# A change to a kernel

A Trainium2 kernel in Tile. Each change is traced through the code before it is run; then its result is given, and at the end why.

## The inputs

From the reference program:

~~~python
D_MODEL = 2048
BATCH = 1
SEQ = 256
DEPTH = 1
DEC_BATCH = 8
DEC_SEQ = 4
PAST_LEN = 2048
PAGE_SIZE = 128
N_META = 16
D_FF = 256 * ((8 * D_MODEL // 3 + 255) // 256)
W_POOL = D_MODEL // 2
W_SSM = D_MODEL // 2
POOL_WINDOWS = (2, 4, 8, 16)
N_POOL_GROUPS = len(POOL_WINDOWS)
POOL_GW = W_POOL // N_POOL_GROUPS
POOL_HIST = max(POOL_WINDOWS) - 1
SSM_GS = 16
N_SSM_GROUPS = W_SSM // SSM_GS
SSM_STATE = 64
W_IN = W_POOL + W_SSM + 2 * D_MODEL
RMS_EPS = 1e-6
kernel_name = "gated_pool_s5_macaron_decoder_step"
~~~

The reference program's inputs, by name, type and shape:

~~~text
x_prompt: float32 [1, 256, 2048]
x_sample: float32 [8, 4, 2048]
state_pool: float32 [1, 8, 15, 1024]
state_ssm_re: float32 [1, 8, 64, 64]
state_ssm_im: float32 [1, 8, 64, 64]
meta_tokens: float32 [16, 2048]
norm_ffn1: float32 [1, 2048]
ffn1_w_gate: float32 [1, 2048, 5632]
ffn1_w_up: float32 [1, 2048, 5632]
ffn1_w_down: float32 [1, 5632, 2048]
norm_mix: float32 [1, 2048]
w_in: float32 [1, 2048, 6144]
b_gate: float32 [1, 4096]
pool_w: float32 [1, 4, 256, 256]
pool_scale: float32 [1, 1024]
ssm_lambda_re: float32 [1, 64, 64]
ssm_lambda_im: float32 [1, 64, 64]
ssm_log_dt: float32 [1, 64]
ssm_b_re: float32 [1, 64, 64, 16]
ssm_b_im: float32 [1, 64, 64, 16]
ssm_c_re: float32 [1, 64, 16, 64]
ssm_c_im: float32 [1, 64, 16, 64]
ssm_d: float32 [1, 1024]
glu_w: float32 [1, 1024, 1024]
glu_b: float32 [1, 1024]
w_branch_a: float32 [1, 1024, 2048]
w_branch_b: float32 [1, 1024, 2048]
w_out: float32 [1, 2048, 2048]
norm_ffn2: float32 [1, 2048]
ffn2_w_gate: float32 [1, 2048, 5632]
ffn2_w_up: float32 [1, 2048, 5632]
ffn2_w_down: float32 [1, 5632, 2048]
final_norm: float32 [2048]
~~~

## The kernel

This version passes the check below. Parts that the changes do not touch are left out, as marked.

~~~python
import math
from contextlib import ExitStack
import concourse.bass as bass
import concourse.tile as tile
from concourse import mybir
from concourse.masks import make_identity
from concourse._compat import with_exitstack
F32 = mybir.dt.float32
F32R = mybir.dt.float32r
I32 = mybir.dt.int32
AF = mybir.ActivationFunctionType
ALU = mybir.AluOpType
PSUM = bass.MemoryType.PSUM
DRAM = bass.MemoryType.DRAM
P = 128
D = 2048
KD = D // P
DFF = 5632
NF = DFF // P
NMETA = 16
NPR = 256
NB = 8
NS = 4
NT = NMETA + NPR + NB * NS
NL = NT - NMETA
S0 = NMETA + NPR
EPS = 1e-6
FC = 4
KC = 4
AHEAD = 1
RAW = 4
SETRATE = 1.25
MIXRATE = 2.2
WP = 1024
KW = WP // P
HIST = 15
WINDOWS = (2, 4, 8, 16)
NJ = 32
JB = 2
NA = S0 // 16
NTV = 16 + NA
PAUSE = 2
FILL = 3
LAG = 6
BUFS = 6
KUFS = 6
MAGIC = 12582912.0
RSQRT_BITS = 1597463007.0 - 2147483648.0
TOK = [(0, 128), (128, 128), (256, 48)]
VROWS = {"norm_ffn1": (0, 16), "norm_mix": (16, 16), "norm_ffn2": (32, 16), "final_norm": (48, 16),
# ... lines 51 to 68 left out
def nm(g, s):
    g.uid += 1
    return f"{s}_{g.uid}"
def weight_order():
    def cols(name, c0, kd):
        return [(name, k0, KC, c0) for k0 in range(0, kd, KC)]
    def ffn_order(i):
        out = []
        down = lambda c: [(f"ffn{i}_w_down", c * FC, FC, q * 256) for q in range(8)]
        for p in range(NF // 2):
            out += cols(f"ffn{i}_w_gate", p * 256, KD) + cols(f"ffn{i}_w_up", p * 256, KD)
            if p >= 3 and p % 2 == 1:
                out += down((p - 3) // 2)
        return out + down(NF // FC - 1)
# ... lines 83 to 99 left out
class Weights:
    def __init__(self, g, pool):
        self.g, self.pool = g, pool
        self.order = weight_order()
        self.raw, self.parts = {}, {}
        self.loaded = self.nhi = self.nlo = self.used = 0
    def load(self):
        if self.loaded >= len(self.order):
            return
        g, i = self.g, self.loaded
        name, k0, kk, c0 = self.order[i]
        if name == "pool_w":
            src = g.I[name][0].rearrange("g (k p) c -> p (g k) c", p=P)[:, k0:k0 + kk]
        else:
            src = g.I[name][0][k0 * P:(k0 + kk) * P, c0:c0 + 256].rearrange("(k p) c -> p k c", p=P)
        self.raw[i] = self.pool.tile([P, KC, 256], F32, tag="raw", name=nm(g, "raw"), bufs=RAW)
        g.nc.sync.dma_start(self.raw[i], src)
        self.loaded += 1
    def high(self):
        i = self.nhi
        if i < len(self.order):
            hi = self.pool.tile([P, KC, 256], F32R, tag="whi", name=nm(self.g, "whi"), bufs=AHEAD + 2)
            self.g.nc.scalar.copy(hi, self.raw[i])
            self.parts[i] = hi
            self.nhi += 1
    def low(self):
        i = self.nlo
        if i < len(self.order):
            raw, hi = self.raw.pop(i), self.parts[i]
            lo = self.pool.tile([P, KC, 256], F32R, tag="wlo", name=nm(self.g, "wlo"), bufs=AHEAD + 2)
            self.g.nc.vector.tensor_tensor(lo, raw, hi.bitcast(F32), ALU.subtract)
            self.parts[i] = hi, lo
            self.nlo += 1
    def take(self, *key):
        i = self.used
        assert self.order[i] == key and self.nlo > i, (self.order[i], key)
        self.used += 1
        return self.parts.pop(i)
def setup(ctx, tc, I):
    g = Ctx()
    nc = tc.nc
    g.tc, g.nc, g.I = tc, nc, I
    g.uid = 0
    g.side, g.rate, g.owed, g.post, g.paused = None, 0, 0.0, [], False
    g.dram = ctx.enter_context(tc.tile_pool(name="dram", bufs=1, space=DRAM))
    g.const = ctx.enter_context(tc.tile_pool(name="const", bufs=1))
    g.w = Weights(g, ctx.enter_context(tc.tile_pool(name="wpool", bufs=2)))
    g.act = ctx.enter_context(tc.tile_pool(name="act", bufs=1))
    g.parts = {"X": (g.act, 2 * KD)}
    g.psum = ctx.enter_context(tc.tile_pool(name="psum", bufs=5, space=PSUM))
    g.psaux = ctx.enter_context(tc.tile_pool(name="psaux", bufs=3, space=PSUM))
    g.ident = g.const.tile([P, P], F32, name="ident")
    make_identity(nc, g.ident)
    g.ones = g.const.tile([P, P], F32, name="ones")
    nc.vector.memset(g.ones, 1.0)
    g.vec = g.const.tile([P, 120], F32, name="vec")
    g.hc = g.const.tile([P, NT + NTV + 2], F32, name="hc")
    g.isc = g.dram.tile([32, JB, NT], F32R, name="isc")
    return g
def load_vectors(g, pool):
    nc, I = g.nc, g.I
    vr = pool.tile([P, P], F32, name="vr")
    for name, (r0, n) in VROWS.items():
        src = I[name] if name == "final_norm" else I[name][0]
        nc.gpsimd.dma_start(vr[r0:r0 + n], src.rearrange("(k p) -> k p", p=P))
    nc.gpsimd.dma_start(g.hc, I["consts"])
    def turn(r0, n):
        ps = bank(g, "vt", aux=True)
        nc.tensor.transpose(ps[:, :n], vr[:n], g.ident[:n, :n])
        nc.vector.tensor_copy(g.vec[:, r0:n], ps[:, r0:n])
    return turn
def vcol(g, name, i):
    c = VROWS[name][0] + i
    return g.vec[:, c:c + 1]
def step(g):
# ... lines 175 to 179 left out
    while g.owed >= 1.0:
        g.owed -= 1.0
        got = next(g.side, None) if g.side is not None else None
        if got is None:
            g.side = None
        if got == PAUSE:
            g.rate, g.owed, g.paused = 0, 0.0, True
def flush(g):
    post, g.post = g.post, []
    for f in post:
        f()
def drain(g):
    while g.side is not None:
        if next(g.side, None) is None:
            g.side = None
def mm3(g, ps, wh, wl, x, start, stop):
    mm = g.nc.tensor.matmul
    mm(ps, wh, x[0], start=start, stop=False)
    mm(ps, wh, x[1], start=False, stop=False)
    mm(ps, wl, x[0], start=False, stop=stop)
def bank(g, name, aux=False):
    return (g.psaux if aux else g.psum).tile([P, 512], F32, tag="ps", name=nm(g, name))
def part(g, which, n):
    pool, bufs = g.parts[which]
    return pool.tile([P, NT], F32R, tag=which, name=nm(g, which), bufs=bufs)[:, :n]
def split(g, src, n, which, scale=None):
    nc = g.nc
    hi, lo = part(g, which, n), part(g, which, n)
    if scale is None:
        nc.scalar.copy(hi, src)
        nc.vector.tensor_tensor(lo, src, hi.bitcast(F32), ALU.subtract)
    else:
        nc.scalar.activation(hi, src, AF.Copy, scale=scale)
        nc.vector.scalar_tensor_tensor(lo, src, scale, hi.bitcast(F32), ALU.mult, ALU.subtract)
    return hi, lo
def splits(g, srcs, n, which):
    nc = g.nc
    out = [(part(g, which, n), part(g, which, n)) for _ in srcs]
    for (hi, lo), src in zip(out, srcs):
        nc.scalar.copy(hi, src)
    for (hi, lo), src in zip(out, srcs):
        nc.vector.tensor_tensor(lo, src, hi.bitcast(F32), ALU.subtract)
    return out
class Norm:
    def __init__(self, g, gain, n, which):
        self.g, self.gain, self.n, self.which = g, gain, n, which
        self.x = []
        self.acc = None
        self.sqs = []
        self.ss = self.r = None
        self.toks = [(0, P), (P, P), (n - P, P)]
    def add(self, xts, squares=True):
        g, n, nc = self.g, self.n, self.g.nc
        new = [(part(g, self.which, n), part(g, self.which, n)) for _ in xts]
        gain = [vcol(g, self.gain, len(self.x) + i) for i in range(len(xts))]
        for (hi, lo), xt, c in zip(new, xts, gain):
            nc.scalar.activation(hi, xt, AF.Copy, scale=c)
        if squares:
            self.summed()
            for xt in xts:
                self.square(xt)
        for (hi, lo), xt, c in zip(new, xts, gain):
            nc.vector.scalar_tensor_tensor(lo, xt, c, hi.bitcast(F32), ALU.mult, ALU.subtract)
        self.x.extend(new)
    def square(self, xt):
        g, n, nc = self.g, self.n, self.g.nc
        if self.acc is None:
            self.acc = g.act.tile([P, NT], F32, tag="acc", name=nm(g, "acc"))[:, :n]
            nc.scalar.activation(self.acc, xt, AF.Square)
        else:
            sq = g.act.tile([P, NT], F32, tag="sq", name=nm(g, "sq"), bufs=2)[:, :n]
            nc.scalar.activation(sq, xt, AF.Square)
            self.sqs.append(sq)
    def summed(self):
        for sq in self.sqs:
            self.g.nc.vector.tensor_tensor(self.acc, self.acc, sq, ALU.add)
        self.sqs.clear()
    def inverse(self):
        g, nc = self.g, self.g.nc
        y = g.act.tile([P, 3], F32, tag="rt", name=nm(g, "rt"))
        if self.ss is None:
            self.summed()
            ps = bank(g, "ss", aux=True)
            for i, (t0, tn) in enumerate(self.toks):
                nc.tensor.matmul(ps[:, 2 * i:2 * i + 2], self.acc[:, t0:t0 + tn], g.ones[:, :2], start=True, stop=True)
            rsqrt(g, y, ps[:, 0:6:2], [P, 3])
        else:
            nc.vector.tensor_reduce(y, self.ss, mybir.AxisListType.X, ALU.add)
            rsqrt(g, y, y, [P, 3])
        return y
    def begin(self):
        g = self.g
        y = self.inverse()
        self.dg = g.act.tile([P, 3, P], F32, tag="dg", name=nm(g, "dg"))
        g.nc.vector.tensor_tensor(self.dg, g.ident.unsqueeze(1).to_broadcast([P, 3, P]),
                                  y.unsqueeze(2).to_broadcast([P, 3, P]), ALU.mult)
    def spread(self):
        g = self.g
        pr = bank(g, "rb", aux=True)
        for i, (t0, tn) in enumerate(self.toks):
            g.nc.tensor.matmul(pr[:, t0:t0 + tn], g.ones, self.dg[:, i, :tn], start=True, stop=True)
        return pr[:, :self.n]
    def finish(self):
        self.r = self.g.act.tile([P, NT], F32, tag="rs_y", name=nm(self.g, "rs_y"), bufs=1)[:, :self.n]
        self.g.nc.vector.tensor_copy(self.r, self.spread())
    def scaled(self, xts, pool, pr):
        g, n, nc = self.g, self.n, self.g.nc
        held = None
        for m, xt in enumerate(list(xts) + [None]):
            if xt is not None:
                xn = pool.tile([P, NT], F32, tag="gs", name=nm(g, "xn"), bufs=2)[:, :n]
                nc.vector.scalar_tensor_tensor(xn, xt, vcol(g, self.gain, m), pr, ALU.mult, ALU.mult)
            if held is not None:
                nc.vector.tensor_tensor(held[1], held[2], held[0].bitcast(F32), ALU.subtract)
            if xt is not None:
                held = part(g, self.which, n), part(g, self.which, n), xn
                nc.scalar.copy(held[0], xn)
                self.x.append(held[:2])
                yield 1
def rsqrt(g, y, src, shape):
    V = g.nc.vector
    v, h, t = (g.act.tile(shape, F32, tag=f"rv{i}", name=nm(g, "rv")) for i in range(3))
    q = g.act.tile(shape, I32, tag="rq", name=nm(g, "rq"))
    V.tensor_scalar(v, src, 1.0 / D, EPS, ALU.mult, ALU.add)
    V.tensor_scalar(h, src, 0.5 / D, 0.5 * EPS, ALU.mult, ALU.add)
    V.tensor_scalar(q, v.bitcast(I32), -0.5, RSQRT_BITS, ALU.mult, ALU.add)
    cur = q.bitcast(F32)
    for _ in range(3):
        V.tensor_tensor(t, cur, cur, ALU.mult)
        V.tensor_tensor(t, t, h, ALU.mult)
        V.scalar_tensor_tensor(y, t, 1.5, cur, ALU.subtract, ALU.mult)
        cur = y
def load_x(g, tp, norm):
    nc, I = g.nc, g.I
    xp = I["x_prompt"][0]
    xs = I["x_sample"].rearrange("b s d -> (b s) d")
    Q = KC * P
    NQ = D // Q
    tks = []
    norm.ss = tp.tile([P, 3, NQ], F32, name="ss")
    nc.vector.memset(norm.ss, 1.0)
    rest = NT - 2 * P
    norm.toks = [(0, P), (P, P), (2 * P, rest)]
    def fetch(c):
        cs = slice(c * Q, (c + 1) * Q)
        tk = [tp.tile([P, Q], F32, tag=f"tok{i}", name=nm(g, "tok"), bufs=2) for i in range(3)]
        nc.sync.dma_start(tk[0][NMETA:], xp[0:P - NMETA, cs])
        nc.sync.dma_start(tk[0][:NMETA], I["meta_tokens"][:, cs])
        nc.sync.dma_start(tk[1], xp[P - NMETA:2 * P - NMETA, cs])
        nc.sync.dma_start(tk[2][:NMETA], xp[2 * P - NMETA:, cs])
        nc.sync.dma_start(tk[2][NMETA:rest], xs[:, cs])
        tks.append(tk)
    def turn(c):
        tk = tks[c]
        pss = []
        for f in range(KC):
            ps = bank(g, "tx", aux=f % 4 != 3)
            for t, (t0, tn) in zip(tk, norm.toks):
                nc.tensor.transpose(ps[:, t0:t0 + tn], t[:tn, f * P:(f + 1) * P], g.ident[:tn, :tn])
            pss.append(ps[:, :NT])
            norm.add([pss[f]], False)
            nc.vector.tensor_copy(g.x[c * KC + f], pss[f])
        for i, t in enumerate(tk):
            tn = P if i < 2 else rest
            sq = tp.tile([P, Q], F32, tag="sqt", name=nm(g, "sqt"), bufs=1)
            nc.scalar.activation(sq[:tn], t[:tn], AF.Square, accum_out=norm.ss[:tn, i, c:c + 1])
    return fetch, turn
def proj(g, name, c0, xs, n, kd, before=None):
    ps = [bank(g, "pj")[:, :n] for _ in range(2)]
    for k0 in range(0, kd, KC):
        if before is not None:
            before(k0 // KC)
        wh, wl = g.w.take(name, k0, KC, c0)
        for kk in range(KC):
            k = k0 + kk
            for f in range(2):
                fs = slice(f * P, (f + 1) * P)
                mm3(g, ps[f], wh[:, kk, fs], wl[:, kk, fs], xs[k], k == 0, k == kd - 1)
        step(g)
    return ps
def ffn(g, pool, norm, i, hpart, done, before=None):
    nc, n = g.nc, norm.n
    h = []
    nchunk = NF // FC
    def gate_up(p):
        gs = []
        pg = proj(g, f"ffn{i}_w_gate", p * 256, norm.x, n, KD, before if p == 0 else None)
        if p == 0:
            norm.begin()
        def gated():
            if norm.r is None:
                norm.finish()
            for ps in pg:
                t = pool.tile([P, NT], F32, tag="gs", name=nm(g, "gs"), bufs=2)[:, :n]
                nc.vector.tensor_tensor(t, ps, norm.r, ALU.mult)
                nc.scalar.activation(t, t, AF.Silu)
                gs.append(t)
        g.post.append(gated)
        pu = proj(g, f"ffn{i}_w_up", p * 256, norm.x, n, KD)
        def upped():
            us = [pool.tile([P, NT], F32, tag="us", name=nm(g, "us"), bufs=2)[:, :n] for _ in range(2)]
            for f in range(2):
                nc.vector.tensor_tensor(us[f], pu[f], norm.r, ALU.mult)
            for f in range(2):
                nc.vector.tensor_tensor(us[f], us[f], gs[f], ALU.mult)
            h.extend(splits(g, us, n, hpart))
        g.post.append(upped)
        if p == 0 and before is not None:
            g.started()
    def added(m, ps):
        xm = g.x[m][:, NT - n:]
        nc.vector.scalar_tensor_tensor(xm, ps, 0.5, xm, ALU.mult, ALU.add)
    def down(c):
        for q in range(8):
            wh, wl = g.w.take(f"ffn{i}_w_down", c * FC, FC, q * 256)
            pss = []
            for dd in range(2):
                ds_ = slice(dd * P, (dd + 1) * P)
                ps = bank(g, "dn")[:, :n]
                for kk in range(FC):
                    mm3(g, ps, wh[:, kk, ds_], wl[:, kk, ds_], h[c * FC + kk], kk == 0, kk == FC - 1)
                pss.append(ps)
            def out(m=q * 2, pss=pss):
                for dd in range(2):
                    added(m + dd, pss[dd])
                if c == nchunk - 1:
                    done(m)
            step(g)
            g.post.append(out)
    for p in range(NF // 2):
        gate_up(p)
        if p >= 3 and p % 2 == 1:
            down((p - 3) // 2)
    down(nchunk - 1)
def dexp(g, pool, dst, src):
    nc = g.nc
    shape = [P, NJ]
    a, n, q, rd = (pool.tile(shape, F32, tag=f"ex{i}", name=nm(g, "ex")) for i in range(4))
    ni = pool.tile(shape, I32, tag="exi", name=nm(g, "exi"))
# ... lines 419 to 430 left out
def ssm_setup(g):
    nc, I, tc = g.nc, g.I, g.tc
    V = nc.vector
    tt, ts_, stt = V.tensor_tensor, V.tensor_scalar, V.scalar_tensor_tensor
    C = g.const
    g.rdec = C.tile([P, NJ], F32, name="rdec")
    g.clhs = [C.tile([P, NJ, 32], F32, name=f"clhs{i}") for i in range(3)]
    g.esc = [g.dram.tile([P, 3, JB, NT], F32, name=f"esc{b}") for b in range(NJ // JB)]
    g.bsc = [g.dram.tile([P, 3 * JB, P], F32R, name=f"bsc{b}") for b in range(NJ // JB)]
    tv = g.hc[:, NT:NT + NTV]
    with ExitStack() as cs_:
        sp = cs_.enter_context(tc.tile_pool(name="ssmset", bufs=1))
        T = lambda name, shape, **k: sp.tile(shape, F32, name=nm(g, name), tag=name, **k)
        pr = T("pr", [96, P])
# ... lines 445 to 448 left out
        for _ in range(3):
            yield 1
        V.tensor_copy(pr[64:96].rearrange("j (a p) -> j a p", a=2), ld[64:96].unsqueeze(2).to_broadcast([32, 2, 64]))
        ps = bank(g, "pt", aux=True)
# ... lines 453 to 475 left out
        sp = c1.enter_context(tc.tile_pool(name="ssmtab", bufs=1))
        T = lambda name, shape, **k: sp.tile(shape, F32, name=nm(g, name), tag=name, **k)
        Tr, Ti = T("Tr", [P, NJ, NTV]), T("Ti", [P, NJ, NTV])
        HJ = NJ // 2
# ... lines 480 to 569 left out
        sp = cs_.enter_context(tc.tile_pool(name="ssmmat", bufs=1))
        T = lambda name, shape, **k: sp.tile(shape, F32, name=nm(g, name), tag=name, **k)
# ... lines 572 to 597 left out
        SB = [P, NJ, 16]
        bb = [T(f"bb{i}", SB) for i in range(2)]
        for i, name in enumerate(("ssm_b_re", "ssm_b_im")):
            nc.gpsimd.dma_start(bb[i], I[name][0].rearrange("(j a) p c -> (a p) j c", a=2))
        bc = lambda t: t.unsqueeze(2).to_broadcast(SB)
# ... lines 603 to 605 left out
        tt(m2, bb[1], bc(ci), ALU.mult)
        tt(bx[0], m1, m2, ALU.subtract)
        yield 1
        tt(m1, bb[0], bc(ci), ALU.mult)
# ... lines 610 to 614 left out
        cs = [T(f"cs{i}", [P, 8, 64]) for i in range(3)]
        for i, name in enumerate(("ssm_c_im", "ssm_c_re")):
            nc.gpsimd.dma_start(cs[2 - i], I[name][0].rearrange("(i g) c p -> (g c) i p", i=8))
        tt(cs[0], cs[1], cs[2], ALU.subtract)
        yield 1
        cx = [T(f"cx{i}", [P, 8, 2, 64]) for i in range(3)]
# ... lines 621 to 624 left out
        G = 4
        bds = {}
        def spread(h, i):
            if i == 0:
                bds[h] = T("bd", [P, G, 3, P], bufs=2)
                nc.gpsimd.memset(bds[h], 0.0)
            hj = slice(h * G, (h + 1) * G)
            bv = bds[h][:, :, i, :96].rearrange("p j (r a c) -> p j r a c", r=3, a=2)
            for a in range(2):
                for r in range(3):
                    nc.scalar.copy(bv[a * 64:(a + 1) * 64, :, r, a], bx[i][a * 64:(a + 1) * 64, hj])
            for r in range(2):
                nc.scalar.copy(bds[h][:, :, i, 96 + r * NB:96 + (r + 1) * NB], ah[i][:, :, hj].rearrange("p b j -> p j b"))
        def turned(h, q, jj, bl):
            ps = bank(g, "bt", aux=True)
            for i in range(3):
                nc.tensor.transpose(ps[:, i * P:(i + 1) * P], bds[h][:, q * JB + jj, i], g.ident)
            b3 = bl[:, jj * 3:jj * 3 + 3].rearrange("p i s -> p (i s)")
            nc.scalar.copy(b3, ps[:, :3 * P])
            tt(b3[64:96 + NB], ps[64:96 + NB, :3 * P], b3[64:96 + NB].bitcast(F32), ALU.subtract)
        ind = T("ind", [32, NT])
        nc.gpsimd.dma_start(ind, I["starts"])
        indr = sp.tile([32, JB, NT], F32R, name="indr")
        for h in range(NJ // G + 1):
# ... lines 649 to 653 left out
            if h < NJ // G:
                for i in range(3):
                    spread(h, i)
                    yield 1
            if h >= 1:
                for q in range(G // JB):
                    bl = sp.tile([P, 3 * JB, P], F32R, name=nm(g, "bl"), tag="bl", bufs=2)
# ... lines 661 to 664 left out
        for i in range(3):
            for q in range(2):
# ... lines 667 to 669 left out
                nc.scalar.activation(g.clhs[i][:, q * 16:(q + 1) * 16].rearrange("p j c -> p (j c)"), ps,
                                     AF.Copy, scale=-1.0 if i == 1 else 1.0)
                yield 1
class Scan:
    def __init__(self, g, sp, usc, stk):
        self.g, self.sp, self.usc, self.up = g, sp, usc, stk
        self.st = g.mix.tile([P, 2, NB + 1, NJ], F32, name="states")
        self.stk = [sp.tile([P, JB, NT], F32R, name=f"stk{i}") for i in range(2)]
        for t in self.stk:
            g.nc.gpsimd.dma_start(t[96:], g.isc)
        self.sparts = []
        self.yps = {}
    def tile(self, name, bufs):
        return self.sp.tile([P, JB, NT], F32, tag=name, name=nm(self.g, name), bufs=bufs)
    def load(self, sb):
        g, sp, nc = self.g, self.sp, self.g.nc
        i, half = divmod(sb, 4 // JB)
        ee = sp.tile([P, 3, JB, NT], F32, tag="ee", name=nm(g, "ee"), bufs=2)
        bl = sp.tile([P, 3 * JB, P], F32R, tag="bl", name=nm(g, "bl"), bufs=1)
        nc.gpsimd.dma_start(self.stk[sb % 2][:96], self.up[i][half * JB:(half + 1) * JB].rearrange("j r t -> r j t"))
        nc.gpsimd.dma_start(bl, g.bsc[sb])
        nc.gpsimd.dma_start(ee, g.esc[sb])
        if half == 0:
            self.u = sp.tile([P, NL], F32, tag="u", name=nm(g, "u"), bufs=2)
            nc.gpsimd.dma_start(self.u, self.usc[i])
        return dict(ee=ee, bl=bl, bu={}, u=self.u)
    def into(self, sb, s, k):
        ri, jj = ((2, 0), (2, 1), (1, 0), (1, 1), (0, 0), (0, 1))[k]
        if jj == 0:
            s["bu"][ri] = self.tile("bu", BUFS)
        ps = bank(self.g, "bu", aux=True)[:, :NT]
        self.g.nc.tensor.matmul(ps, s["bl"][:, jj * 3 + ri], self.stk[sb % 2][:, jj], start=True, stop=True)
        self.g.nc.scalar.copy(s["bu"][ri][:, jj], ps)
    def outof(self, sb, s):
        g = self.g
        i, half = divmod(sb, 4 // JB)
        if half == 0:
            self.yps[i] = bank(g, "yps", aux=True)[:, :NL]
        for jj in range(JB):
            o = (half * JB + jj) * 32
            for k, h in enumerate((2, 1, 0)):
                g.nc.tensor.matmul(self.yps[i][o:o + 32], g.clhs[h][:, sb * JB + jj], s["k"][h][:, jj, NMETA:],
                                   start=k == 0, stop=k == 2)
    def act(self, i, u):
        g, nc = self.g, self.g.nc
        y = g.act.tile([P, NT], F32, tag="acc", name=nm(g, "gy"))[:, :NL]
        w = g.act.tile([P, NT], F32, tag="rs_y", name=nm(g, "gw"))[:, :NL]
        nc.vector.scalar_tensor_tensor(y, u, vcol(g, "ssm_d", i), self.yps[i], ALU.mult, ALU.add)
        nc.scalar.activation(w, y, AF.Square)
        yield 1
        nc.vector.scalar_tensor_tensor(w, w, 1.0 / 0.044715, y, ALU.add, ALU.mult)
        nc.scalar.activation(w, w, AF.Sigmoid, scale=2.0 * 0.044715 * math.sqrt(2.0 / math.pi))
        yield 1
        nc.vector.tensor_tensor(y, y, w, ALU.mult)
        self.sparts.append(split(g, y, NL, "Y"))
        yield 1
    def rows(self, sb, s):
        g, nc = self.g, self.g.nc
        tt = nc.vector.tensor_tensor
        scan = lambda o, f, x: nc.vector.tensor_tensor_scan(fl(o), fl(f), fl(x), 0.0, ALU.mult, ALU.add)
        fl = lambda x: x.rearrange("p j t -> p (j t)")
        L = lambda x: x[:, :, NMETA:]
# ... lines 732 to 734 left out
        d0 = self.tile("d0", 1)
# ... lines 736 to 738 left out
        k1, k3, k2 = (self.tile("kk", KUFS) for _ in range(3))
# ... lines 740 to 742 left out
        def states():
            for ri, h in enumerate((k2, k3)):
                tt(self.st[:, ri, :, js].rearrange("p k j -> p j k"), k1[:, :, S0 - 1::NS], h[:, :, S0 - 1::NS],
                   ALU.subtract)
        return [lambda: tt(k1, bs, er, ALU.mult),
                lambda: tt(k3, bi, ed, ALU.mult),
                lambda: tt(k3, k1, k3, ALU.subtract),
                lambda: scan(gr, d0, k3),
                lambda: tt(k2, br, es, ALU.mult),
                lambda: tt(k2, k1, k2, ALU.subtract),
                lambda: scan(gi, d0, k2),
                lambda: tt(L(bs), L(gr), L(gi), ALU.add),
# ... lines 755 to 758 left out
    def run(self):
# ... lines 760 to 767 left out
        for sb in range(nb):
            cur = nxt
            rows = self.rows(sb, cur)
            nxt = self.load(sb + 1) if sb + 1 < nb else None
            for n, row in enumerate(rows):
                row()
                if nxt is not None and 5 <= n < 11:
                    self.into(sb + 1, nxt, n - 5)
                if prev is not None and n == 3:
                    self.outof(sb - 1, prev)
                    if sb % (4 // JB) == 0:
                        acts = self.act((sb - 1) // (4 // JB), prev["u"])
                yield 1
                if acts is not None and n >= 6 and next(acts, None) is None:
                    acts = None
            prev = cur
        self.outof(nb - 1, prev)
        yield 1
        yield from self.act(KW - 1, prev["u"])
    def store(self, O, sp):
        g, nc = self.g, self.g.nc
        for ri in range(2):
# ... lines 790 to 792 left out
            for c0, cn, dst in ((0, NJ, pm), (NJ, P, sm[0:P]), (NJ + P, P, sm[P:2 * P])):
                ps = bank(g, "so", aux=True)
                nc.tensor.transpose(ps[:cn, :P], src[:, c0:c0 + cn], g.ident)
                so = sp.tile([P, P], F32, tag="so", name=nm(g, "so"), bufs=2)
                nc.scalar.copy(so[:cn], ps[:cn, :P])
                nc.gpsimd.dma_start(dst, so[:cn])
                yield 1
class Pool:
    def __init__(self, g, O):
        self.g, self.O = g, O
        pool, bufs = g.parts["Y"]
        T = lambda: pool.tile([P, NT], F32, tag="Y", name=nm(g, "pt"), bufs=bufs)
        self.u, self.d = [T(), T()], T()
        self.s = [T(), T()]
        LE = HIST + NS
        cut = lambda t, k: t[:, k * NB * LE:(k + 1) * NB * LE].rearrange("p (b t) -> p b t", t=LE)
        t1, t2 = T(), T()
        self.e, self.f = [cut(t1, 0), cut(t1, 1)], [cut(t2, 0), cut(t2, 1)]
        self.LE = LE
    def fetch(self, p):
        g = self.g
        self.hist = g.mix.tile([NB * HIST, 2 * P], F32, tag="hist", name=nm(g, "hist"), bufs=1)
        src = g.I["state_pool"][0].rearrange("b t w -> (b t) w")
        g.nc.gpsimd.dma_start(self.hist, src[:, p * 2 * P:(p + 1) * 2 * P])
    def turn(self, p):
        g, n = self.g, NB * HIST
        th = bank(g, "ph", aux=True)
        for f in range(2):
            g.nc.tensor.transpose(th[:, f * n:(f + 1) * n], self.hist[:, f * P:(f + 1) * P], g.ident[:n, :n])
        for f in range(2):
            g.nc.scalar.copy(self.e[f][:, :, :HIST], th[:, f * n:(f + 1) * n].rearrange("p (b t) -> p b t", t=HIST))
    def tiles(self, p, pss, out):
        g, nc = self.g, self.g.nc
        for u, e, ps in zip(self.u, self.e, pss):
            nc.scalar.copy(u, ps)
            nc.scalar.copy(e[:, :, HIST:], ps[:, S0:].rearrange("p (b s) -> p b s", s=NS))
        for f in range(2):
            out.append(self.means(WINDOWS[p], self.u[f], self.e[f]))
        g.post.append(lambda: self.keep(p))
    def means(self, w, u, e):
        g, LE = self.g, self.LE
        tt, stt = g.nc.vector.tensor_tensor, g.nc.vector.scalar_tensor_tensor
        d = self.d[:, :NL]
        s, es, k, a = u, e, 1, 0
        while k < w:
            s2, e2 = self.s[a], self.f[a]
            tt(s2[:, 2 * k - 1:S0], s[:, 2 * k - 1:S0], s[:, k - 1:S0 - k], ALU.add)
            tt(e2[:, :, 2 * k - 1:], es[:, :, 2 * k - 1:], es[:, :, k - 1:LE - k], ALU.add)
            s, es, k, a = s2, e2, 2 * k, a ^ 1
        stt(d[:, :NPR], s[:, NMETA:S0], 1.0 / w, u[:, NMETA:S0], ALU.mult, ALU.subtract)
        stt(d[:, NPR:].rearrange("p (b s) -> p b s", s=NS), es[:, :, HIST:], 1.0 / w, e[:, :, HIST:],
            ALU.mult, ALU.subtract)
        return split(g, d, NL, "Y")
    def keep(self, p):
        g, nc, O = self.g, self.g.nc, self.O
        nt = NT - (S0 - HIST)
        tp = bank(g, "po", aux=True)
        for f in range(2):
            nc.tensor.transpose(tp[:nt, f * P:(f + 1) * P], self.u[f][:, S0 - HIST:], g.ident)
        up = g.mix.tile([nt, 2 * P], F32, tag="up", name=nm(g, "up"), bufs=1)
        nc.scalar.copy(up, tp[:nt, :2 * P])
        cs = slice(p * 2 * P, (p + 1) * 2 * P)
        nc.gpsimd.dma_start(O[2][0, 0, :, cs], up[:HIST])
        nc.gpsimd.dma_start(O[3][0, :, HIST - NS:, cs], up[HIST:])
def mixer(g, norm, O, ps0):
    nc = g.nc
    live = [(a[:, NMETA:], b[:, NMETA:]) for a, b in norm.x]
    msc = [g.dram.tile([P, NL], F32, name=f"msc{m}") for m in range(KD)]
    gsc = [g.dram.tile([P, NL], F32, name=f"gsc{m}") for m in range(KD)]
    usc, stks, merged = [], [], []
    Z = lambda: g.act.tile([P, NT], F32, tag="sq", name=nm(g, "z"), bufs=2)[:, :NL]
    def u_in(i, ps):
        u = Z_(i)
        nc.scalar.copy(u, ps[:, NMETA:])
        hi, lo = uparts[i % 2]
        nc.scalar.copy(hi, ps)
        nc.vector.tensor_tensor(lo, ps, hi.bitcast(F32), ALU.subtract)
        uk = g.dram.tile([P, NL], F32, name=nm(g, "usc"))
        nc.sync.dma_start(uk, u)
        stk = g.dram.tile([4, 96, NT], F32R, name=nm(g, "stk"))
        for k, x in enumerate((hi, lo, hi)):
            nc.gpsimd.dma_start(stk[:, k * 32:(k + 1) * 32], x)
        usc.append(uk)
        stks.append(stk)
    Z_ = lambda i: Z()
    def gate(ps, c):
        z = Z()
        nc.scalar.activation(z, ps, AF.Sigmoid, bias=vcol(g, "b_gate", c))
        return z
    with ExitStack() as cm:
        g.mix = cm.enter_context(g.tc.tile_pool(name="mix", bufs=1))
        with ExitStack() as cs:
            sp = cs.enter_context(g.tc.tile_pool(name="scan", bufs=1))
            scan = Scan(g, sp, usc, stks)
            pool = Pool(g, O)
            uparts = [(part(g, "Y", NT), part(g, "Y", NT)) for _ in range(2)]
            for p in range(KW // 2):
                ps = proj(g, "w_in", WP + p * 256, norm.x, NT, KD) if p else ps0
                g.post += [lambda i=2 * p + f, q=ps[f]: u_in(i, q) for f in range(2)]
                if p == 0:
                    g.side, g.rate = scan.run(), MIXRATE
                    g.owed = -LAG * MIXRATE
            dparts, aparts = [], []
            for p in range(KW // 2):
                pool.fetch(p)
                ps = proj(g, "w_in", p * 256, norm.x, NT, KD, lambda c, p=p: pool.turn(p) if c == 3 else None)
                g.post.append(lambda p=p, ps=ps: pool.tiles(p, ps, dparts))
            flush(g)
            nc.gpsimd.dma_start(O[3][0, :, :HIST - NS], g.I["state_pool"][0, :, NS:])
            for q in range(4):
                if q % 2 == 0:
                    wh, wl = g.w.take("pool_w", 2 * q, 4, 0)
                for f in range(2):
                    ps = bank(g, "pw")[:, :NL]
                    for k in range(2):
                        fs = slice(f * P, (f + 1) * P)
                        kk = 2 * (q % 2) + k
                        mm3(g, ps, wh[:, kk, fs], wl[:, kk, fs], dparts[2 * q + k], k == 0, k == 1)
                    g.post.append(lambda i=2 * q + f, ps=ps: aparts.append(
                        split(g, ps, NL, "Y", vcol(g, "pool_scale", i))))
                if q % 2:
                    step(g)
            for p in range(KD // 2):
                pg = proj(g, "w_in", 2 * WP + p * 256, live, NL, KD)
                z = []
                g.post.append(lambda: z.extend(gate(pg[f], 2 * p + f) for f in range(2)))
                pa = proj(g, "w_branch_a", p * 256, aparts, NL, KW)
                def gated(p=p, z=z, pa=pa):
                    for f in range(2):
                        nc.vector.tensor_tensor(z[f], pa[f], z[f], ALU.mult)
                        nc.sync.dma_start(msc[2 * p + f], z[f])
                g.post.append(gated)
            for p in range(KD // 2):
                pg = proj(g, "w_in", 2 * WP + D + p * 256, live, NL, KD)
                def gated(p=p, pg=pg):
                    for f in range(2):
                        nc.sync.dma_start(gsc[2 * p + f], gate(pg[f], KD + 2 * p + f))
                g.post.append(gated)
            flush(g)
            drain(g)
        mixb = cm.enter_context(g.tc.tile_pool(name="mixb", bufs=1))
        g.side, g.rate = scan.store(O, mixb), 0.5
        s2 = []
        for p in range(KW // 2):
            ps = proj(g, "glu_w", p * 256, scan.sparts, NL, KW)
            def glu(p=p, ps=ps):
                z, y = [Z() for _ in range(2)], [mixb.tile([P, NL], F32, tag="y", name=nm(g, "y"), bufs=2) for _ in range(2)]
                for f in range(2):
                    m = 2 * p + f
                    hi, lo = scan.sparts[m]
                    nc.scalar.activation(z[f], ps[f], AF.Sigmoid, bias=vcol(g, "glu_b", m))
                    nc.vector.tensor_tensor(y[f], hi.bitcast(F32), lo.bitcast(F32), ALU.add)
                for f in range(2):
                    nc.vector.tensor_tensor(y[f], y[f], z[f], ALU.mult)
                s2.extend(splits(g, y, NL, "Y"))
            g.post.append(glu)
        for p in range(KD // 2):
            T = lambda name: mixb.tile([P, NL], F32, tag=name, name=nm(g, name), bufs=4)
            zm = []
            for f in range(2):
                z, ma = T("zb"), T("ma")
                nc.gpsimd.dma_start(z, gsc[2 * p + f])
                nc.gpsimd.dma_start(ma, msc[2 * p + f])
                zm.append((z, ma))
            ps = proj(g, "w_branch_b", p * 256, s2, NL, KW)
            def merge(ps=ps, zm=zm):
                for f, (z, ma) in enumerate(zm):
                    nc.vector.tensor_tensor(z, ps[f], z, ALU.mult)
                    nc.vector.tensor_tensor(z, z, ma, ALU.add)
                merged.extend(splits(g, [z for z, _ in zm], NL, "X"))
            g.post.append(merge)
        flush(g)
    return merged
def final(g, ctx, O):
    nc = g.nc
    yp = ctx.enter_context(g.tc.tile_pool(name="yout", bufs=1))
    norm = Norm(g, "final_norm", NL, "Y")
    toks = norm.toks
    ys = [yp.tile([P, D], F32, name=f"y{i}") for i in range(3)]
    held = []
    def turn(m, four):
        pss = []
        for i, (t0, tn) in enumerate(toks):
            ps = bank(g, "ty", aux=True)
            for q in range(4):
                nc.tensor.transpose(ps[:, q * P:(q + 1) * P], four[q][:, t0:t0 + tn], g.ident)
            pss.append(ps)
        return pss
    def keep(m, four):
        for i, ps in enumerate(turn(m, four)):
            eng = nc.vector.tensor_copy if i == 1 else nc.scalar.copy
            eng(ys[i][:, m * P:(m + 4) * P], ps)
    def done(m):
        norm.summed()
        for k in (m, m + 1):
            norm.square(g.x[k][:, NMETA:])
        for k in (m, m + 1):
            xg = yp.tile([P, NL], F32, tag="xg", name=nm(g, "xg"), bufs=8)
            nc.scalar.activation(xg, g.x[k][:, NMETA:], AF.Copy, scale=vcol(g, "final_norm", k))
            held.append(xg)
        if m % 4 == 2 and m < KD - 2:
            g.post.append(lambda four=list(held): keep(m - 2, four))
            held.clear()
    def close():
        norm.summed()
        r = norm.inverse()
        pss = turn(KD - 4, held)
        c1 = (KD - 4) * P
        cut = NPR + NB * NS - 2 * P
        dst = (O[0][0, 0:P], O[0][0, P:2 * P], O[1].rearrange("b s d -> (b s) d"))
        own = (0, 0, P - cut)
        scale = ((nc.vector, 0), (nc.scalar, 1), (nc.vector, 2))
        for eng, i in scale:
            for y, src, cols in ((ys[i][:, :c1], ys[i][:, :c1], slice(0, c1)),
                                 (ys[i][:, c1:], pss[i], slice(c1, D))):
                if eng is nc.vector:
                    nc.vector.tensor_scalar(y, src, r[:, i:i + 1], None, ALU.mult)
                else:
                    nc.scalar.activation(y, src, AF.Copy, scale=r[:, i:i + 1])
                (nc.sync if i != 1 else nc.scalar).dma_start(dst[i][:, cols], y[own[i]:])
    return done, close
def body(ctx, tc, I, O):
# ... lines 1015 to 1017 left out
    n1 = Norm(g, "norm_ffn1", NT, "X")
    n2 = Norm(g, "norm_mix", NT, "X")
    xsc = [g.dram.tile([P, NL], F32, name=f"xsc{m}") for m in range(KD)]
    with ExitStack() as c1:
        xpool = c1.enter_context(tc.tile_pool(name="xp1", bufs=1))
        fpool = c1.enter_context(tc.tile_pool(name="ffn1", bufs=1))
        g.parts["H"] = (fpool, 4 * FC)
        g.x = [xpool.tile([P, NT], F32, tag="x", name=f"x{m}", bufs=KD) for m in range(KD)]
        ct = ExitStack()
        tp = ct.enter_context(tc.tile_pool(name="tok", bufs=1))
        warm = tp.tile([P, 1], F32, name="warm")
# ... lines 1029 to 1041 left out
                fetch(2)
                g.w.load()
                fetch(3)
                g.w.load()
                turn(1)
                g.w.high()
                g.w.low()
            elif c + 1 < 4:
                turn(c + 1)
            if c == 3:
                vturn(16, 120)
        def started():
            ct.close()
            g.side, g.rate = ssm_setup(g), SETRATE
        def done(m):
            n2.summed()
            for k in (m, m + 1):
                n2.square(g.x[k])
                nc.gpsimd.dma_start(xsc[k], g.x[k][:, NMETA:])
        g.started = started
        ffn(g, fpool, n1, 1, "H", done, before)
        flush(g)
        g.rate = 0
        while not g.paused and next(g.side) != PAUSE:
            pass
        for _ in range(FILL):
            next(g.side)
        n2.begin()
        drain(g)
        pr = n2.spread()
        more = n2.scaled(g.x, fpool, pr)
        ps0 = proj(g, "w_in", WP, n2.x, NT, KD, lambda c: [next(more, None) for _ in range(2 * KC if c == 0 else KC)])
    ypool = ctx.enter_context(tc.tile_pool(name="acty", bufs=1))
    g.parts["Y"] = (ypool, 2 * KD)
    merged = mixer(g, n2, O, ps0)
    with ExitStack() as c2:
        xpool = c2.enter_context(tc.tile_pool(name="xp2", bufs=1))
        fpool = c2.enter_context(tc.tile_pool(name="ffn2", bufs=1))
        n3 = Norm(g, "norm_ffn2", NL, "Y")
        g.x = [xpool.tile([P, NT], F32, tag="x", name=f"xx{m}", bufs=KD) for m in range(KD)]
        for m in range(KD):
            nc.gpsimd.dma_start(g.x[m][:, NMETA:], xsc[m])
        for p in range(KD // 2):
            ps = proj(g, "w_out", p * 256, merged, NL, KD)
            def out(p=p, ps=ps):
                xs = [g.x[2 * p + f][:, NMETA:] for f in range(2)]
                for f in range(2):
                    nc.vector.tensor_tensor(xs[f], ps[f], xs[f], ALU.add)
                n3.add(xs)
            g.post.append(out)
        done, close = final(g, c2, O)
        ffn(g, fpool, n3, 2, "X", done)
        flush(g)
        flush(g)
        close()
INS = ["x_prompt", "x_sample", "state_pool", "state_ssm_re", "state_ssm_im", "meta_tokens",
       "norm_ffn1", "ffn1_w_gate", "ffn1_w_up", "ffn1_w_down", "norm_mix", "w_in", "b_gate", "pool_w",
       "pool_scale", "ssm_lambda_re", "ssm_lambda_im", "ssm_log_dt", "ssm_b_re", "ssm_b_im", "ssm_c_re",
       "ssm_c_im", "ssm_d", "glu_w", "glu_b", "w_branch_a", "w_branch_b", "w_out", "norm_ffn2",
       "ffn2_w_gate", "ffn2_w_up", "ffn2_w_down", "final_norm"]
OUTS = [(1, NPR, D), (NB, NS, D), (1, 1, HIST, WP), (1, NB, HIST, WP),
        (1, 1, 64, 64), (1, 1, 64, 64), (1, NB, 64, 64), (1, NB, 64, 64)]
def kernel(**inputs):
# ... lines 1105 to 1110 left out
    I = {n: nc.dram_tensor(f"in_{n}", a.shape, mybir.dt.from_np(a.dtype), kind="ExternalInput").ap()
         for n, a in arrays.items()}
    O = [nc.dram_tensor(f"out_{i}", s, F32, kind="ExternalOutput").ap() for i, s in enumerate(OUTS)]
# ... lines 1114 to 1118 left out
~~~

## The check

Each version is built for the chip and then run in the instruction-level simulator with its race detector on. The run must end, and the outputs must be finite and agree with the reference within bounds. A version can fail by a data race, a semaphore race, a deadlock, NaN or inf, wrong values, a read of memory that it has not written, or a refusal by the build. The simulator fills memory that was never written with NaN and refuses most reads of bytes that still belong to an earlier tile. Tile gives a tile its slot at its first write; tiles of one tag take their slots in the order in which the code first writes them, while other ready work may be reordered; a deadlock over slots is found when the kernel is built.

## Change 1, to the kernel above

~~~diff
--- before.py
+++ after.py
@@ -282,20 +282,6 @@
     def finish(self):
         self.r = self.g.act.tile([P, NT], F32, tag="rs_y", name=nm(self.g, "rs_y"), bufs=1)[:, :self.n]
         self.g.nc.vector.tensor_copy(self.r, self.spread())
-    def scaled(self, xts, pool, pr):
-        g, n, nc = self.g, self.n, self.g.nc
-        held = None
-        for m, xt in enumerate(list(xts) + [None]):
-            if xt is not None:
-                xn = pool.tile([P, NT], F32, tag="gs", name=nm(g, "xn"), bufs=2)[:, :n]
-                nc.vector.scalar_tensor_tensor(xn, xt, vcol(g, self.gain, m), pr, ALU.mult, ALU.mult)
-            if held is not None:
-                nc.vector.tensor_tensor(held[1], held[2], held[0].bitcast(F32), ALU.subtract)
-            if xt is not None:
-                held = part(g, self.which, n), part(g, self.which, n), xn
-                nc.scalar.copy(held[0], xn)
-                self.x.append(held[:2])
-                yield 1
 def rsqrt(g, y, src, shape):
     V = g.nc.vector
     v, h, t = (g.act.tile(shape, F32, tag=f"rv{i}", name=nm(g, "rv")) for i in range(3))
@@ -821,11 +807,12 @@
             g.nc.tensor.transpose(th[:, f * n:(f + 1) * n], self.hist[:, f * P:(f + 1) * P], g.ident[:n, :n])
         for f in range(2):
             g.nc.scalar.copy(self.e[f][:, :, :HIST], th[:, f * n:(f + 1) * n].rearrange("p (b t) -> p b t", t=HIST))
-    def tiles(self, p, pss, out):
+    def tiles(self, p, pss, r, out):
         g, nc = self.g, self.g.nc
-        for u, e, ps in zip(self.u, self.e, pss):
-            nc.scalar.copy(u, ps)
-            nc.scalar.copy(e[:, :, HIST:], ps[:, S0:].rearrange("p (b s) -> p b s", s=NS))
+        for u, ps in zip(self.u, pss):
+            nc.vector.tensor_tensor(u, ps, r, ALU.mult)
+        for u, e in zip(self.u, self.e):
+            nc.scalar.copy(e[:, :, HIST:], u[:, S0:].rearrange("p (b s) -> p b s", s=NS))
         for f in range(2):
             out.append(self.means(WINDOWS[p], self.u[f], self.e[f]))
         g.post.append(lambda: self.keep(p))
@@ -860,24 +847,26 @@
     msc = [g.dram.tile([P, NL], F32, name=f"msc{m}") for m in range(KD)]
     gsc = [g.dram.tile([P, NL], F32, name=f"gsc{m}") for m in range(KD)]
     usc, stks, merged = [], [], []
-    Z = lambda: g.act.tile([P, NT], F32, tag="sq", name=nm(g, "z"), bufs=2)[:, :NL]
+    Z = lambda: g.act.tile([P, NT], F32, tag="sq", name=nm(g, "z"), bufs=2)
     def u_in(i, ps):
-        u = Z_(i)
-        nc.scalar.copy(u, ps[:, NMETA:])
+        if norm.r is None:
+            norm.finish()
+        u = Z()
+        nc.vector.tensor_tensor(u, ps, norm.r, ALU.mult)
         hi, lo = uparts[i % 2]
-        nc.scalar.copy(hi, ps)
-        nc.vector.tensor_tensor(lo, ps, hi.bitcast(F32), ALU.subtract)
+        nc.scalar.copy(hi, u)
+        nc.vector.tensor_tensor(lo, u, hi.bitcast(F32), ALU.subtract)
         uk = g.dram.tile([P, NL], F32, name=nm(g, "usc"))
-        nc.sync.dma_start(uk, u)
+        nc.sync.dma_start(uk, u[:, NMETA:])
         stk = g.dram.tile([4, 96, NT], F32R, name=nm(g, "stk"))
         for k, x in enumerate((hi, lo, hi)):
             nc.gpsimd.dma_start(stk[:, k * 32:(k + 1) * 32], x)
         usc.append(uk)
         stks.append(stk)
-    Z_ = lambda i: Z()
     def gate(ps, c):
-        z = Z()
-        nc.scalar.activation(z, ps, AF.Sigmoid, bias=vcol(g, "b_gate", c))
+        z = Z()[:, :NL]
+        nc.vector.tensor_tensor(z, ps, norm.r[:, NMETA:], ALU.mult)
+        nc.scalar.activation(z, z, AF.Sigmoid, bias=vcol(g, "b_gate", c))
         return z
     with ExitStack() as cm:
         g.mix = cm.enter_context(g.tc.tile_pool(name="mix", bufs=1))
@@ -896,7 +885,7 @@
             for p in range(KW // 2):
                 pool.fetch(p)
                 ps = proj(g, "w_in", p * 256, norm.x, NT, KD, lambda c, p=p: pool.turn(p) if c == 3 else None)
-                g.post.append(lambda p=p, ps=ps: pool.tiles(p, ps, dparts))
+                g.post.append(lambda p=p, ps=ps: pool.tiles(p, ps, norm.r, dparts))
             flush(g)
             nc.gpsimd.dma_start(O[3][0, :, :HIST - NS], g.I["state_pool"][0, :, NS:])
             for q in range(4):
@@ -936,7 +925,7 @@
         for p in range(KW // 2):
             ps = proj(g, "glu_w", p * 256, scan.sparts, NL, KW)
             def glu(p=p, ps=ps):
-                z, y = [Z() for _ in range(2)], [mixb.tile([P, NL], F32, tag="y", name=nm(g, "y"), bufs=2) for _ in range(2)]
+                z, y = [Z()[:, :NL] for _ in range(2)], [mixb.tile([P, NL], F32, tag="y", name=nm(g, "y"), bufs=2) for _ in range(2)]
                 for f in range(2):
                     m = 2 * p + f
                     hi, lo = scan.sparts[m]
@@ -1054,9 +1043,8 @@
             ct.close()
             g.side, g.rate = ssm_setup(g), SETRATE
         def done(m):
-            n2.summed()
+            n2.add(g.x[m:m + 2])
             for k in (m, m + 1):
-                n2.square(g.x[k])
                 nc.gpsimd.dma_start(xsc[k], g.x[k][:, NMETA:])
         g.started = started
         ffn(g, fpool, n1, 1, "H", done, before)
@@ -1066,11 +1054,9 @@
             pass
         for _ in range(FILL):
             next(g.side)
+        drain(g)
+        ps0 = proj(g, "w_in", WP, n2.x, NT, KD)
         n2.begin()
-        drain(g)
-        pr = n2.spread()
-        more = n2.scaled(g.x, fpool, pr)
-        ps0 = proj(g, "w_in", WP, n2.x, NT, KD, lambda c: [next(more, None) for _ in range(2 * KC if c == 0 else KC)])
     ypool = ctx.enter_context(tc.tile_pool(name="acty", bufs=1))
     g.parts["Y"] = (ypool, 2 * KD)
     merged = mixer(g, n2, O, ps0)
~~~

### Trace

1. The diff, hunk by hunk.
 - `scaled` goes. It made `xn` tiles (tag `gs`) and the `X` parts of n2 from `pr`.
 - `Pool.tiles` takes `r`. `u` becomes `ps * r` on VectorE, and `e[:, :, HIST:]` is copied from `u`.
 - `Z` now yields a full `[P, NT]` tile, tag `sq`, 2 slots.
 - `u_in` calls `norm.finish()` once and multiplies by `norm.r`. It then splits `u` and stores `u[:, NMETA:]`.
 - `gate` multiplies by `norm.r[:, NMETA:]`, then applies Sigmoid.
 - The `pool.tiles` lambda passes `norm.r`. `glu` slices `Z()[:, :NL]`.
 - `done` in `body` uses `n2.add(g.x[m:m + 2])`, which fills tag `X` (32 slots).
 - `n2.begin()` moves behind `ps0 = proj(...)`, and `spread`/`scaled` are not called there. `norm.r` of n2 (tag `rs_y` in `g.act`, `bufs=1`) is new in the mixer.

2. `n2.add` in `done`. Are the `X` slots free? n1 holds 16 pairs, which is all 32 slots. `done` runs only for `c == nchunk - 1`, i.e. c = 10. `gate_up(21)`, the last reader of `norm.x` of n1, is coded before `down(10)`, so the slots are released by earlier work. First trip m=0: gains are columns 16 and 17, and `len(self.x)` is 0. Middle m=8: `len(self.x)` is 8. Last m=14: 14 and 15. The gain index equals the feature tile, and `norm_mix` columns come from `vturn(16, 120)`. The adds read `g.x[m]` after `added`. `flush(g)` runs the last post before `n2.x` is consumed. Values and slots hold.

3. Are the squares complete at `n2.begin()`? `inverse` calls `self.summed()` since `ss` is None. The `acc` tile is filled by `square`, and two `sq` tiles at most stay pending: `add` calls `summed()` before its two squares. The last pair is summed in `inverse`. The projection between does not touch `acc` or `sq`, and `drain(g)` has already ended the side generator. Token pieces are (0,128), (128,128), (176,128). Columns 176 to 255 are written twice in `spread` by matmuls with `start=True` from equal values, and `MATMUL`s complete in program order per the Trainium skill's TensorE page. This closes.

4. Algebra. n2.x now holds gain*x without the reciprocal root, and every consumer of `w_in` must scale by r. The consumers are `u_in` (scaled), `tiles` (scaled), and both gate loops through `gate` (scaled, bias after). `w_branch_a`, `w_branch_b` and `glu_w` take derived data that is already scaled. History in `e[:, :, :HIST]` is raw state, and the fresh part comes from scaled `u`. All `w_in` consumers are covered.

5. Operands. `tensor_tensor(u, ps, norm.r, ALU.mult)` has one PSUM input and one SBUF input. The Trainium skill's PSUM page permits a VectorE instruction one tensor input from PSUM. Shapes: `ps` 304, `r` 304, `Z()` 304; in `gate`, 288 against `norm.r[:, 16:]`, also 288. In `gate`, `z` is written and then activated in place. Legal, with no growth in the `sq` slot, which was already `[P, NT]`.

6. Who writes `norm.r` before the first read? `u_in` is posted for `ps0` first and tests `norm.r is None`. `pool.tiles` evaluates `norm.r` when the post runs, after all eight `u_in` posts. It is written in time.

7. How long does `norm.r` live, and who else uses its slot? `finish` makes it as `tag="rs_y", ... bufs=1` in `g.act`. Its last readers are the `gate` calls of the second gate loop, up to `2 * WP + D + 7 * 256`, just before `flush(g); drain(g)`. In the same span `Scan.act` writes `w = g.act.tile([P, NT], F32, tag="rs_y", ...)` with `nc.scalar.activation(w, y, AF.Square)`. One slot is shared by two live names. Before the change, n2 never called `finish`, so `w` found only n1's finished `r` there.

8. When is the first `w` written in code order? `g.side = scan.run()` is set at p=0 with `g.owed = -LAG * MIXRATE`, that is 6 steps of lag at 2.2 per step. `outof` and `acts` start at `sb % 2 == 0`, n=3, with `prev` set, hence sb=2, and `next(acts, None)` from n=6. `rows` is partly left out. It has at least 11 entries, since `into` uses n=5..10. With about 13 entries the first `w` is near yield 33, which is 15 steps after the lag, about step 21 plus a little for the unseen prologue. Steps available: 12 in the remaining u projections and 16 in the pool projections. So the first `w` falls around the pool projections, well ahead of the gate loops, which take dozens of further steps. A few more rows do not move it behind them: the second gate loop alone adds 32 steps, and the first adds 48.

9. Can the scheduler escape by running the later gates first? `w` needs the slot, which is released only after all accessors of `norm.r`, among them every `u_in`, `gate` and `pool.tiles`. Follow what the gates need. The `z` tiles use tag `sq` with 2 slots. The pair of p=0 is released only by `gated` with `pa`, then its DMA. `pa` needs `aparts`, which are `split(..., "Y", ...)` tiles. The `sparts` of act 0 are also tag `Y`, `split(g, y, NL, "Y")`, coded after `y * w`. Tiles of one tag are first written in code order, so the `Y` tiles of `aparts`, coded later, cannot be written before act 0's split.

10. The ring: act 0's `w` waits for the release of `norm.r`. That release waits for the gates of p≥1. They wait for `sq` slots freed by `gated` of p=0, which waits for `aparts`. Those wait in tag `Y` behind `sparts[0]`, which waits for `w`. It does close.

11. A second ring supports it. The blocked act 0 keeps `y` (tag `acc`, one slot). Act 1's `y`, the reader of `yps[1]`, therefore waits and its `psaux` bank stays held. With further `yps` tiles the 3 aux banks fill, and `into`, `Pool.turn` and `Pool.keep` ask for banks of that same tag. Either path ends in the same stall.

12. Remaining places. `n1.r` is last read in `upped` of p=21, before n2's `finish`. `n3.finish` comes after `drain(g)` of the scan. In `glu`, `Z()[:, :NL]` matches `ps[f]` of 288. `Pool.keep` reads `self.u`, now scaled, as the reference state needs. No fault in these.

13. Weighing. Arithmetic, operand rules and first-write checks hold. The single `rs_y` slot is held by `norm.r` from the first `u_in` to the last `gate` while `Scan.act` must take it in the middle, and the dependence ring does not rely on timing. The build's slot allocation should find it before any value is computed. Only an unseen detail of `step` or `run` delaying every act past the last gate would avoid it, and the printed rate speaks against that. The forecast is a deadlock over slots.

Verdict before the run: it deadlocks (chance of passing: 4 in 100).

### Result

The version deadlocked.

~~~text
DeadlockException: Deadlock detected!
Tile gw_1768_11731 (needed by I-11733, InstActivation from kernel.py::704) is waiting for a slot of tag 'rs_y' of pool 'act' (bufs=1); all of that tag's slots are held by rs_y_1579_10641.
Tile bu_1780_11789 (needed by I-11790, InstMatmult from kernel.py::687) is waiting for a slot of tag 'ps' of pool 'psaux' (bufs=3); all of that tag's slots are held by bu_1770_11736, bu_1771_11742, po_1773_11771.
Tile raw_1795_11876 (needed by I-11877, InstDMACopy from kernel.py::116) is waiting for a slot of tag 'raw' of pool 'wpool' (bufs=4); all of that tag's slots are held by raw_1753_11657, raw_1766_11728, raw_1776_11780, raw_1784_11826.
If the tiles on a line above must be live at the same time, raise bufs= for their tag or give some of them another tag.
  line 1100, in kernel: with tile.TileContext(nc) as tc, ExitStack() as ctx:
~~~

## Trying a fix

Steps 7 and 10 found it: `gw_1768_11731` waits for `rs_y` of `act` (bufs=1), held by `rs_y_1579_10641`, the mixer's `norm.r`. `w` needs another slot during the mixer; `dg` is idle between n2's `finish` and n3's `begin`, and is large enough.

~~~diff
--- before.py
+++ after.py
@@ -700,5 +700,5 @@
         g, nc = self.g, self.g.nc
         y = g.act.tile([P, NT], F32, tag="acc", name=nm(g, "gy"))[:, :NL]
-        w = g.act.tile([P, NT], F32, tag="rs_y", name=nm(g, "gw"))[:, :NL]
+        w = g.act.tile([P, NT], F32, tag="dg", name=nm(g, "gw"))[:, :NL]
         nc.vector.scalar_tensor_tensor(y, u, vcol(g, "ssm_d", i), self.yps[i], ALU.mult, ALU.add)
         nc.scalar.activation(w, y, AF.Square)
~~~

`w` no longer waits for `norm.r`, so the ring opens. `dg` is sized for 384 floats and `w` takes 304, so SBUF does not grow. `spread` inside `finish` reads n2's `dg` before the first act, and `drain(g)` ends the acts before n3's `begin`. The risk is a second fault that the deadlock hid, in left-out code or in the values; the printed arithmetic and slots speak against it. Chance of passing: 90 in 100.

The patched version passed the check.

The pass confirms that `w` in tag `dg` removes the deadlock and that no second fault stops this check; the patched version was not run on a chip. It does not prove step 10's ring through `Y` and `sq`, nor each hunk alone. The patch cures the fault for the check and keeps every line of the change. It adds slot order between `w` and `dg` only.

## Why change 1 failed

The deciding rule, from the message and the code, is that a tile of a `bufs=1` tag waits for its slot until the last use of the tile that holds it, and the build deadlocks if that use cannot come before the waiting tile is served. In the kernel before the change `w` used `rs_y` too, but n2 never called `finish`; it used `pr` through `scaled`, and n1's `r` was already dead.

On a chip. The build stops while the instructions are being ordered, so no program exists and nothing reaches a chip.

The trace in hindsight. The forecast was right. Step 7 decided it. Step 8 placed the first `w` in the pool projections, which the `po` tile among the `psaux` holders supports; the step rested partly on left-out `run` and `rows` lines. One detail of step 8 is false: `outof` is called for every `sb` with `prev` set, so it starts at sb=1, and only `acts` waits for sb=2; the estimate for `w` does not change.

Step 11 is false: "its `psaux` bank stays held. With further `yps` tiles the 3 aux banks fill". The message lists two `bu` tiles and one `po` tile as holders and no `yps`, and it is act 0's `w` that blocks.

The ring in step 10 through `Y` and `sq` appears in no line of the message. The message shows that `norm.r` holds the slot `w` needs, but it does not name what keeps the later readers of `norm.r` from running, so the rest of the ring is inferred from the code. The patched version passing settles the doubts about scaling, `X` slots and operand rules in steps 2 to 6 for this check.

To carry over. When a change makes a tile of a `bufs=1` tag live through a longer phase, list every other request for that tag, including those in generators interleaved with the phase, and look for one that comes between its first write and its last read. If there is one, check that the last read can run without it; if it cannot, the build deadlocks.
